# A change to a kernel

A Trainium2 kernel in Tile. Each change is traced through the code before it is run; then its result is given, and at the end why.

## The inputs

From the reference program:

~~~python
D_MODEL = 1024
BATCH = 1
SEQ = 512
DEPTH = 2
MLA_HEADS = 8
QK_NOPE_DIM = 64
QK_ROPE_DIM = 32
V_HEAD_DIM = 64
Q_LORA_RANK = 256
KV_LORA_RANK = 128
QK_HEAD_DIM = QK_NOPE_DIM + QK_ROPE_DIM
D_ATTN = MLA_HEADS * V_HEAD_DIM
ROPE_THETA = 10000.0
Q_BLOCK = 128
SSD_HEADS = 8
SSD_HEAD_DIM = 64
SSD_GROUPS = 2
SSD_STATE = 128
CONV_WIDTH = 4
CHUNK = 128
D_SSD = SSD_HEADS * SSD_HEAD_DIM
D_CONV = D_SSD + 2 * SSD_GROUPS * SSD_STATE
D_MIX = D_ATTN + D_SSD
D_IN = Q_LORA_RANK + KV_LORA_RANK + QK_ROPE_DIM + D_SSD + D_CONV + SSD_HEADS
D_FF = ((-(-8 * D_MODEL // 3) + 255) // 256) * 256
N_MOD = 6
EPS = 1e-6
kernel_name = "hymba_mla_ssd_adaln_block"
~~~

The reference program's inputs, by name, type and shape:

~~~text
x: float32 [1, 512, 1024]
c: float32 [1, 1024]
positions: int32 [1, 512]
norm1_w: float32 [2, 1024]
norm2_w: float32 [2, 1024]
w_ada: float32 [2, 1024, 6144]
b_ada: float32 [2, 6144]
w_in: float32 [2, 1024, 1960]
q_a_norm_w: float32 [2, 256]
w_q_up: float32 [2, 256, 768]
kv_a_norm_w: float32 [2, 128]
w_kv_up: float32 [2, 128, 1024]
q_nope_norm_w: float32 [2, 64]
q_pe_norm_w: float32 [2, 32]
k_nope_norm_w: float32 [2, 64]
k_pe_norm_w: float32 [2, 32]
conv_w: float32 [2, 4, 1024]
conv_b: float32 [2, 1024]
dt_bias: float32 [2, 8]
a_log: float32 [2, 8]
d_skip: float32 [2, 8]
ssd_norm_w: float32 [2, 512]
w_out: float32 [2, 1024, 1024]
w_gate_up: float32 [2, 1024, 5632]
w_down: float32 [2, 2816, 1024]
~~~

## The kernel

This version passes the check below. Parts that the changes do not touch are left out, as marked.

~~~python
from contextlib import ExitStack, contextmanager, nullcontext
import numpy as np
import concourse.bass as bass
import concourse.tile as tile
from concourse import mybir
from concourse._compat import with_exitstack
F32 = mybir.dt.float32
F32R = mybir.dt.float32r
BF16 = mybir.dt.bfloat16
I32 = mybir.dt.int32
AF = mybir.ActivationFunctionType
ALU = mybir.AluOpType
AX = mybir.AxisListType
PSUM = bass.MemoryType.PSUM
DRAM = bass.MemoryType.DRAM
PLAN = {
    'AD': 0x40220,
    'AGH': 1,
    'N': (5, 1),
    'NZ': (1, 0),
    'AP': (41, 27),
    'AS2': 8210,
    'WW': 18,
    'GE': (2, 2),
    'GS': (13, 2),
    'ZM': (0x1f1, 0xd7),
    'AU': 0xdf3,
    'GX': (13, 30),
    'ZL': (3, 4),
    'SA': (33, 55),
    'CP': (0x10, 0x7a),
# ... lines 32 to 43 left out
    'ON': (17, 55),
    'LT': (31, 7),
    'AM': (1, 0),
    'SD': (46, 25),
    'RX': (24, 21),
    'MP': (1, 1),
    'AR': (0x1, 0x1),
    'XL': (144, 88),
    'DD': (44, 4),
    'GL': (105, 20),
    'SM': (16, 42),
    'RD': (27, 22),
    'BD': (22, 45),
# ... lines 57 to 71 left out
P = 128
S = 512
D = 1024
KT = D // P
L = 2
H = 8
NOPE = 64
ROPE = 32
QKD = NOPE + ROPE
QR = 256
KVR = 128
NCH = S // P
DFF = 2816
FT = DFF // P
EPS = 1e-6
SCALE = QKD ** -0.5
MASKV = -3.0e38
B_IN, B_UP, B_OUT, B_GU, B_DN = 0, 16, 19, 27, 71
NBLK = 93
NR = 424
# ... lines 92 to 96 left out
MAGIC = 12582912.0
TWO_PI = 6.283185307179586
def _two_pi_parts():
    parts, rest = [], TWO_PI
    for n in (9, 20, 31):
        q = float(np.round(rest * 2.0 ** n) / 2.0 ** n)
        parts.append(q)
        rest -= q
    rest += 2.4492935982947064e-16
    parts.append(float(np.float32(rest)))
    return parts
HP = 400
FULL = slice(0, S)
HALVES = (slice(0, S // 2), slice(S // 2, S))
class Tensor:
    def __init__(self, tc):
        self.tc, self.pinned, self.now = tc, False, 0.0
    def _put(self, ins, t):
        if self.pinned:
            self.tc.keep_in_program_order(ins)
            self.now += t
    def matmul(self, out, lhsT, rhs, **kw):
        n = rhs.free_size() / 2400
        if lhsT.free_size() == 64:
            n *= 0.63
        self._put(self.tc.nc.tensor.matmul(out, lhsT, rhs, **kw), 4 * n if rhs.dtype == F32 else n)
    def transpose(self, out, in_, eye):
        self._put(self.tc.nc.tensor.transpose(out, in_, eye), 0.116)
class Kept:
    def __init__(self, tc, eng):
        self.tc, self.eng, self.kept = tc, eng, False
    def __getattr__(self, name):
        f = getattr(self.eng, name)
        def call(*args, **kw):
            i = f(*args, **kw)
            if self.kept:
                self.tc.keep_in_program_order(i)
            return i
        return call
INF = float("inf")
class Stream:
    def __init__(self, steps):
        self.steps = steps
        self.step()
    def step(self):
        self.ready = next(self.steps, None)
def drive(te, streams, back):
    te.pinned = True
    while streams:
        for s in streams + [back]:
            if s.ready is not None and s.ready() <= te.now:
                s.step()
                break
        else:
            te.now = min(s.ready() for s in streams + [back] if s.ready is not None)
            assert te.now < INF
        streams = [s for s in streams if s.ready is not None]
    te.pinned = False
@with_exitstack
def trunk(ctx, tc, xin, cin, pos, eye, consts, small, wada, ws, out):
    nc = tc.nc
    ve, se, ge = Kept(tc, nc.vector), Kept(tc, nc.scalar), nc.gpsimd
    te = Tensor(tc)
    cp = ctx.enter_context(tc.tile_pool(name="cp", bufs=1))
    wp = ctx.enter_context(tc.tile_pool(name="wp", bufs=3))
    tp = ctx.enter_context(tc.tile_pool(name="tp", bufs=3))
    dp = ctx.enter_context(tc.tile_pool(name="dp", bufs=1, space=DRAM))
    pools = {}
    def T(name, shape=None, dt=F32, tag="t", pool=tp, **k):
        return pool.tile(shape or [P, S], dt, name=name, tag=tag, **k)
    def tiny(name, n, bufs=2):
        return tp.tile([P, n], F32, name=name, tag="y" + name.split("_")[0], bufs=bufs)
    def bank(tag, name):
        return pools[tag].tile([P, S], F32, name=name, tag=tag)
    @contextmanager
    def psum(name, **tags):
        with ExitStack() as st:
            for t, n in tags.items():
                pools[t] = st.enter_context(tc.tile_pool(name=f"{name}{t}", bufs=n, space=PSUM, reuse_waits="tile"))
            yield
    ki = cp.tile([P, P], F32, name="ki")
    kc = cp.tile([P, NK], F32, name="kc")
    ones = cp.tile([P, P], F32, name="ones")
    cb = cp.tile([P, D], F32, name="cb")
    posi = cp.tile([P, NCH], I32, name="posi")
    xT = cp.tile([P, KT, S], F32, name="xT")
    sm = [cp.tile([P, NSM], F32, name=f"sm{l}") for l in range(L)]
    ident = ki
    def xload(sl):
        for k in range(0, KT, 2):
            nc.sync.dma_start(xT[:, k:k + 2, sl], xin[:, k:k + 2, sl])
# ... lines 188 to 196 left out
    eps = cp.tile([P, 1], F32, name="eps")
    ve.memset(eps, EPS)
    idb = cp.tile([P, P], BF16, name="idb")
    mkb = cp.tile([P, 4, P], BF16, name="mkb")
    cs2 = cp.tile([P, NCH, 2, 16], F32, name="cs2")
    sn2 = cp.tile([P, NCH, 2, 16], F32, name="sn2")
    def exp_ln_tables():
        tc.keep_in_program_order(nc.scalar.preload_act_table_set("natural_log_exp_and_others"))
    ang, kh = (cp.tile([P, NCH * 16], F32, name=n) for n in ("ang", "kh"))
# ... lines 206 to 213 left out
        ve.tensor_scalar(kk, kk, MAGIC, None, op0=ALU.subtract)
        ve.tensor_scalar(kh, kk, MAGIC * 2048.0, MAGIC * 2048.0, op0=ALU.add, op1=ALU.subtract)
        ve.tensor_tensor(kl, kk, kh, op=ALU.subtract)
        cs = _two_pi_parts()
# ... lines 218 to 221 left out
        ve.tensor_scalar(kk, kk, MAGIC, None, op0=ALU.subtract)
# ... lines 223 to 228 left out
        ve.tensor_tensor(ang, ang, kl, op=ALU.add)
        ve.tensor_scalar(ang, ang, pi, -pi, op0=ALU.min, op1=ALU.max)
    def sines():
        v4 = lambda t: t.rearrange("p (c f) -> p c f", f=16)
        se.activation(sn2[:, :, 0, :], v4(kh), AF.Sin, scale=-1.0)
        se.activation(sn2[:, :, 1, :], v4(kh), AF.Sin)
        se.activation(cs2[:, :, 0, :], v4(ang), AF.Sin)
    def wsplit(raw, name, n, eng=None):
        hi = wp.tile([P, 8, P], F32R, name=f"hi{name}", tag="hi")
        lo = wp.tile([P, 8, P], F32R, name=f"lo{name}", tag="lo")
        se.copy(hi[:, :n], raw[:, :n])
        (eng or ve).tensor_tensor(lo[:, :n], raw[:, :n], hi[:, :n].bitcast(F32), op=ALU.subtract)
        return hi, lo
    def slab(raw, src, name, n, eng=None):
        r2, hi, lo = (t.rearrange("p a b -> p (a b)")[:, 0:n] for t in (
            raw, wp.tile([P, 8, P], F32R, name=f"hi{name}", tag="hi"), wp.tile([P, 8, P], F32R, name=f"lo{name}", tag="lo")))
        nc.sync.dma_start(r2, src[:, 0:n])
        se.copy(hi, r2)
        (eng or ve).tensor_tensor(lo, r2, hi.bitcast(F32), op=ALU.subtract)
        return hi, lo
    def wraw(name):
        return wp.tile([P, 8, P], F32, name=f"raw{name}", tag="raw", bufs=3)
    def wload(l, b, n=8, dst=None, eng=None, scale=None):
        raw = wraw(f"{l}_{b}")
        nc.sync.dma_start(raw[:, :n], ws[l, b].rearrange("p (k m) -> p k m", m=P)[:, :n])
        if scale is not None:
            hi, lo = dst or (wp.tile([P, 8, P], F32R, name=f"{t}{l}_{b}", tag=t) for t in ("hi", "lo"))
            se.activation(hi, raw[:, :n], AF.Identity, scale=scale)
            ve.scalar_tensor_tensor(lo, raw[:, :n], scale, hi.bitcast(F32), op0=ALU.mult, op1=ALU.subtract)
            return hi, lo
        return wsplit(raw, f"{l}_{b}", n, eng)
    def mm3(ps, whi, wlo, xhi, xlo, start, stop, **kw):
        te.matmul(ps, whi, xhi, start=start, stop=False, **kw)
        te.matmul(ps, whi, xlo, start=False, stop=False, **kw)
        te.matmul(ps, wlo, xhi, start=False, stop=stop, **kw)
    def mmrow(ps, h, w, k, c):
        cs = slice(c * P, c * P + P)
        te.matmul(ps[:, 0:NR], h[0][:, k, cs], w[0], start=k == 0, stop=False)
        te.matmul(ps[:, 0:NR], h[1][:, k, cs], w[0], start=False, stop=False)
        te.matmul(ps[:, 0:NR], h[0][:, k, cs], w[1], start=False, stop=k == KT - 1)
    mods = [cp.tile([P, 48], F32, name=f"mods{l}") for l in range(L)]
    gn = [cp.tile([P, 16], F32, name=f"gn{l}") for l in range(L)]
# ... lines 271 to 284 left out
    def ada_fin(l, a, b):
        m = mods[l][:, a:b]
        ve.tensor_tensor(m, m, sm[l][:, C_BADA + a:C_BADA + b], op=ALU.add)
        if a // 8 in (1, 4):
            o = a % 8 + (0 if a // 8 == 1 else 8)
            nw = sm[l][:, C_N1 + o:C_N1 + o + b - a]
            ve.scalar_tensor_tensor(gn[l][:, o:o + b - a], m, 1.0, nw, op0=ALU.add, op1=ALU.mult)
    ada_q = []
    def ada_some(n, pool=None, pin=None):
        for _ in range(n):
            if ada_q:
                l, t = ada_q.pop(0)
                raw = None
                if pool is not None:
                    raw = pool.tile([P, 8, P], F32, name=f"rawa{l}_{t}", tag="rawa", bufs=2)
                ada1(l, t, raw, pin)
                if t % 8 == 7:
                    ada_fin(l, t - 7, t + 1)
# ... lines 303 to 305 left out
        se.activation(y, x, AF.Ln, scale=scale, bias=eps)
        se.activation(y, y, AF.Exp, scale=-0.5)
# ... lines 308 to 314 left out
        ve.scalar_tensor_tensor(y if out is None else out, a, 1.5, y, op0=ALU.add, op1=ALU.mult)
    class Norm:
        def __init__(self, l, which):
            self.l, self.which, self.nm = l, which, f"{l}{which}"
            self.acc = cp.tile([P, S], F32, name=f"acc{self.nm}", tag="acc")
        def add(self, k, sl, eng=None, first=None, last=None):
            x = xT[:, k, sl]
            if first if first is not None else k == 0:
                se.activation(self.acc[:, sl], x, AF.Square)
                return
            n = sl.stop - sl.start
            sq = T(f"sq{self.nm}{k}_{sl.start}")[:, 0:n]
            se.activation(sq, x, AF.Square)
            last = last if last is not None else k == KT - 1
            (ve if last else eng or ge).tensor_tensor(self.acc[:, sl], self.acc[:, sl], sq, op=ALU.add)
        def scale(self, sl, ps=None, rb=None):
            n = sl.stop - sl.start
            nm = f"{self.nm}_{sl.start}"
            if ps is None:
                ps = bank("ms", f"nst{nm}")
                te.matmul(ps[:, 0:n], ones, self.acc[:, sl], start=True, stop=True)
                rb = ps[:, n:2 * n]
            a = T(f"na{nm}")
            rsqrt(a[:, n:2 * n], ps[:, 0:n], 1.0 / D, nm, a[:, 0:n], rb)
            return rb
        def hidden(self, h, sl):
            self.apply(h, self.scale(sl), sl)
        def apply(self, h, rb, sl, ks=range(KT)):
            for k in ks:
                hid(self.l, self.which, h, k, rb, sl)
    def hid(l, which, h, k, rb, sl=slice(0, S), eng=None):
        o = 0 if which == 1 else 8
        so = (0 if which == 1 else 24) + k
        sh = mods[l][:, so:so + 1]
        hh, hl = h
        t = T(f"ht{l}{which}{k}_{sl.start}")
        n = sl.stop - sl.start
        ve.scalar_tensor_tensor(t[:, :n], xT[:, k, sl], gn[l][:, o + k:o + k + 1], rb[:, :n], op0=ALU.mult, op1=ALU.mult)
        se.activation(hh[:, k, sl], t[:, :n], AF.Identity, bias=sh)
        if eng is not None:
            u = T(f"hu{l}{which}{k}_{sl.start}")[:, :n]
            se.activation(u, t[:, :n], AF.Identity, bias=sh)
            return eng.tensor_tensor(hl[:, k, sl], u, hh[:, k, sl].bitcast(F32), op=ALU.subtract)
        return ve.scalar_tensor_tensor(hl[:, k, sl], t[:, :n], sh, hh[:, k, sl].bitcast(F32), op0=ALU.add, op1=ALU.subtract)
    hid_hl = (cp.tile([P, KT, S], F32R, name="hh"), cp.tile([P, KT, S], F32R, name="hl"))
    def split(hi, lo, src, eng=None):
        se.copy(hi, src)
        (eng or ve).tensor_tensor(lo, src, hi.bitcast(F32), op=ALU.subtract)
    def mtile(l, b, h, name, eng=None):
        hi, lo = wload(l, b, eng=eng)
        ps = bank("mm", name)
        for k in range(KT):
            mm3(ps, hi[:, k, :], lo[:, k, :], h[0][:, k, :], h[1][:, k, :], k == 0, k == KT - 1)
        return ps
    def mtiles_halves(l, bs, h, names):
        ws_ = [wload(l, b) for b in bs]
        pss = [bank("mm", n) for i, n in enumerate(names)]
        for sl in HALVES:
            for k in range(KT):
                for (hi, lo), ps in zip(ws_, pss):
                    mm3(ps[:, sl], hi[:, k, :], lo[:, k, :], h[0][:, k, sl], h[1][:, k, sl], k == 0, k == KT - 1)
        return pss
    def mixer(l, h, rows, first):
        s_ = sm[l]
        with tc.tile_pool(name=f"mx{l}", bufs=1) as mp:
            xbc = mp.tile([P, 8, S], F32, name=f"xbc{l}")
            qT = mp.tile([P, H, S], F32, name=f"qT{l}")
            kT = mp.tile([P, H, S], F32, name=f"kT{l}")
            v = mp.tile([P, NCH, S], F32, name=f"v{l}")
            mix = hid_hl
            nfirst = PLAN['N'][l]
            nz = PLAN['NZ'][l]
            zA = mp.tile([P, nz, S], F32, name=f"zA{l}") if nz else None
            zs = {8 + i: zA[:, i, :] for i in range(nz)}
            dtr = mp.tile([P, NCH, H], F32, name=f"dtr{l}")
            ard = dp.tile([4, 8 * P], F32, name=f"ard{l}", tag="ard")
            dt, acs, eacs, dec, cd = (mp.tile([P, 32], F32, name=f"{n}{l}") for n in ("dt", "acs", "eacs", "dec", "cd"))
            def decays():
                c8 = lambda t: t.rearrange("p (c h) -> p c h", h=H)
                tt = T(f"steps{l}")
                u, e_, w_, d_, z_, adt = (tt[:, 32 * i:32 * i + 32] for i in range(6))
                arT = tt[0:32, 192:192 + P]
                ve.tensor_tensor(c8(u), dtr, s_[:, C_DTB:C_DTB + H].unsqueeze(1).broadcast_to([P, NCH, H]), op=ALU.add)
                ve.scalar_tensor_tensor(e_, u, -1.0, u, op0=ALU.mult, op1=ALU.min)
                se.activation(e_, e_, AF.Exp)
                ve.tensor_scalar(w_, e_, 1.0, None, op0=ALU.add)
                ve.tensor_scalar(d_, w_, 1.0, None, op0=ALU.subtract)
                se.activation(w_, w_, AF.Ln)
                ve.tensor_scalar(z_, d_, 0.0, None, op0=ALU.is_equal)
                ve.tensor_tensor(d_, d_, z_, op=ALU.add)
                ve.tensor_tensor(w_, w_, z_, op=ALU.add)
                ve.reciprocal(d_, d_)
                ve.tensor_tensor(w_, w_, d_, op=ALU.mult)
                ve.tensor_tensor(w_, w_, e_, op=ALU.mult)
                ve.scalar_tensor_tensor(dt, u, 0.0, w_, op0=ALU.max, op1=ALU.add)
                se.activation(z_[:, 0:H], s_[:, C_AL:C_AL + H], AF.Exp)
                ve.scalar_tensor_tensor(c8(adt), c8(dt), -1.0, z_[:, 0:H].unsqueeze(1).broadcast_to([P, NCH, H]),
                                        op0=ALU.mult, op1=ALU.mult)
                yield after(0, PLAN['AP'][l])
                aps = bank("ms", f"aps{l}")
                te.matmul(aps[:, 0:32], tri, adt, start=True, stop=True)
                te.matmul(aps[:, 32:64], ones, adt, start=True, stop=True)
                te.matmul(aps[0:32, 64:64 + P], adt, tri, start=True, stop=True)
                ve.tensor_copy(acs, aps[:, 0:32])
                ve.tensor_tensor(dec, aps[:, 32:64], acs, op=ALU.subtract)
                ve.tensor_copy(arT, aps[0:32, 64:64 + P])
                se.activation(cd, aps[:, 32:64], AF.Exp)
                se.activation(dec, dec, AF.Exp)
                se.activation(eacs, acs, AF.Exp)
                nc.sync.dma_start(ard.rearrange("c (h s) -> (c h) s", h=8), arT)
            def after(t, d=0):
                t = (t or te.now) + d
                return lambda: t
            got = {"act": 0, "x": None, "z": None, "edge": True}
            nrm, kept = Norm(l, 2), {}
            def dense():
                tiles = [(t, B_IN + 4 + t) for t in range(nfirst, 12)]
                w = {}
                def load(i):
                    if i < len(tiles) and i not in w:
                        w[i] = wload(l, tiles[i][1], eng=ge if PLAN['ZM'][l] & 1 << tiles[i][0] else None)
                for i, (t, b) in enumerate(tiles):
                    got["edge"] = True
                    yield after(0) if t < 8 + nz else (lambda: 0 if "v" in got else INF)
                    got["edge"] = False
# ... lines 440 to 451 left out
                    else:
                        z = zs[t]
                        se.copy(z, ps)
                        e = T(f"ze{l}{t}")
                        se.activation(e, ps, AF.Exp, scale=-1.0)
                        se.activation(e, e, AF.Ln, bias=1.0)
                        se.activation(e, e, AF.Exp, scale=-1.0)
                        ge.tensor_tensor(z, z, e, op=ALU.mult)
                    if t == 7:
                        got["x"] = te.now + PLAN['GX'][l] / 10
                got["z"] = te.now + PLAN['ZL'][l]
                got["edge"] = True
                yield lambda: max(got.get((n, c), INF) for n in ("am", "sm") for c in range(2))
                for _ in out_proj(l, mix, nrm, HALVES[0], kept):
                    yield after(0)
            def silu(t):
                tc.keep_in_program_order(se.activation(t, t, AF.Silu))
                got["act"] = te.now + PLAN['SA'][l]/10 + t.free_size() / 1200
            def conv(t, ps):
                a = xbc[:, t, :]
                cw = lambda j: s_[:, C_CW + 4 * t + j:C_CW + 4 * t + j + 1]
                se.activation(a, ps, AF.Identity, bias=s_[:, C_CB + t:C_CB + t + 1], scale=cw(3))
                for j in (2, 1, 0):
                    d = 3 - j
                    if j == 2 and PLAN['CP'][l] & 1 << t:
                        y = T(f"cv{l}{t}")
                        se.activation(y, ps, AF.Identity, scale=cw(j))
                        ge.tensor_tensor(a[:, d:], a[:, d:], y[:, :S - d], op=ALU.add)
                        continue
                    ve.scalar_tensor_tensor(a[:, d:], ps[:, :S - d], cw(j), a[:, d:], op0=ALU.mult, op1=ALU.add)
            with tc.tile_pool(name=f"up{l}", bufs=2) as up, psum(f"u{l}", mm=2, ms=2, at=4):
                def one(name, shape, dt=F32):
                    return up.tile(shape, dt, name=f"{name}{l}", tag=name, bufs=1)
                rws = [up.tile([P, 2, NR], F32, name=f"rw{l}{i}", tag="row", bufs=3) for i in range(2)]
                lv, ly = one("lv", [P, 12]), one("ly", [P, 12])
                for c, ps in enumerate(rows()):
                    rw = rws[c // 2][:, c % 2, :]
                    (ve.tensor_copy if PLAN['RW'][l] & 1 << c else se.copy)(rw, ps[:, 0:NR])
                    jk = up.tile([P, S], F32, name=f"jl{l}{c}", tag="lsq", bufs=PLAN['LQ'])
# ... lines 491 to 494 left out
                for c in range(NCH):
# ... lines 496 to 499 left out
                    hi, lo = one(f"lh{c}", [P, 3 * P], F32R), one(f"ll{c}", [P, 3 * P], F32R)
                    split(hi, lo, tps[:, 0:3 * P])
                    lat.append((hi, lo))
                ksq = T(f"ksq{l}", [P, NCH, 32])
# ... lines 504 to 522 left out
                def rope(x, cw, sw, shape, name, re=ve):
                    a = T(f"rp{name}", [P] + shape)
                    cwb, swb = cw.broadcast_to([P] + shape), sw.broadcast_to([P] + shape)
                    re.tensor_tensor(a[:, :, 0:16], x[:, :, 16:32], swb[:, :, 0:16], op=ALU.mult)
                    re.tensor_tensor(a[:, :, 16:32], x[:, :, 0:16], swb[:, :, 16:32], op=ALU.mult)
                    re.tensor_tensor(x, x, cwb, op=ALU.mult)
                    re.tensor_tensor(x, x, a, op=ALU.add)
# ... lines 530 to 534 left out
                def up3(ps, c, i, w, gs, start, stop):
                    hi, lo = (t[:, i * P:i * P + P] for t in lat[c])
                    te.matmul(ps, hi, w[0][:, gs], start=start, stop=False)
                    te.matmul(ps, lo, w[0][:, gs], start=False, stop=False)
                    te.matmul(ps, hi, w[1][:, gs], start=False, stop=stop)
                def heads(src, dst, col, cs, nm):
                    for g in range(2):
                        tq = bank("ms", f"t{nm}{g}")
                        for j in range(4):
                            te.transpose(tq[0:QKD, j * P:j * P + P], src[:, 4 * g + j, :], ident)
                        d = dst[0:QKD, 4 * g:4 * g + 4, cs]
                        t4 = tq[0:QKD, :].rearrange("p (a b) -> p a b", b=P)
                        se.activation(d, t4, AF.Identity, scale=s_[0:QKD, col:col + 1])
                def kv_up(c):
                    cs = slice(c * P, c * P + P)
                    kr = up.tile([P, 2 * NR], F32, name=f"kr{l}{c}", tag="row", bufs=3)
# ... lines 551 to 567 left out
                def q_up(c):
                    cs = slice(c * P, c * P + P)
                    qr = up.tile([P, 2 * NR], F32, name=f"qr{l}{c}", tag="row", bufs=3)
# ... lines 571 to 623 left out
            with tc.tile_pool(name=f"s2{l}", bufs=2) as sp, psum(f"v{l}", ms=2, sc=2, pt=1, op=1, mm=2):
                zB = sp.tile([P, 4 - nz, S], F32, name=f"zB{l}", tag="zB", bufs=1)
                zs.update({8 + nz + i: zB[:, i, :] for i in range(4 - nz)})
                def bc(t, c):
                    return t[:, 8 * c:8 * c + 8].unsqueeze(2).broadcast_to([P, 8, 64])
                def v8(t):
                    return t.rearrange("p (h d) -> p h d", d=64)
                def chunk(c):
                    return slice(c * P, c * P + P)
# ... lines 633 to 635 left out
                def scores(c, h0, g):
# ... lines 637 to 641 left out
                    if c == 0:
                        te.matmul(sc, idb, mkb.rearrange("p a b -> p (a b)"), start=True, stop=True)
                    for e in range(g):
                        te.matmul(scv[:, e, :], qT[0:QKD, h0 + e, chunk(c)], kT[0:QKD, h0 + e, 0:n],
                                  start=c > 0, stop=c == 0, skip_group_check=c == 0)
                        if c > 0:
                            te.matmul(scv[:, e, n - P:n], idb, mkb[:, 0, :], start=False, stop=True)
                    nm = T(f"nm{l}{c}{h0}", [P, 4], tag="nm", bufs=4)
                    ve.tensor_reduce(nm[:, 0:g], scv, axis=AX.X, op=ALU.max, negate=True)
                    p = sp.tile([P, S], F32, name=f"p{l}{c}{h0}", tag="p", bufs=3)
                    for e in range(g):
                        se.activation(p[:, e * n:e * n + n], scv[:, e, :], AF.Exp, bias=nm[:, e:e + 1],
                                      accum_out=sums[c][:, h0 + e:h0 + e + 1])
                    probs[c, h0] = p
                def turn(c, h0, g):
                    p, m = probs[c, h0], g * (c + 1) * P
                    pt = bank("pt", f"pt{l}{c}{h0}")
                    for kb in range(m // P):
                        te.transpose(pt[:, kb * P:kb * P + P], p[:, kb * P:kb * P + P], ident)
                    pT = sp.tile([P, S], F32, name=f"pT{l}{c}{h0}", tag="pT", bufs=3)
                    (ve.tensor_copy if PLAN['PT'][l] & 1 << items.index((c, h0, g)) else se.copy)(pT[:, :m], pt[:, :m])
                    probs[c, h0] = pT
                def values(c, h0, g):
# ... lines 665 to 667 left out
                    for hp in range(h0 - h0 % 2, h0 + g, 2):
                        for kb in range(c + 1):
                            for hh in (hp, hp + 1):
                                pT, o = (probs[c, hh], 0) if g == 1 else (probs[c, h0], (hh - h0) * n)
                                te.matmul(ops[c][64 * (hh % 2):64 * (hh % 2) + 64, hp * 64:hp * 64 + P],
                                          v[:, kb, hh * 64:hh * 64 + 64], pT[:, o + kb * P:o + kb * P + P],
                                          start=kb == 0, stop=kb == c)
                    if h0 + g == H:
# ... lines 676 to 701 left out
                def norms():
                    for what, c in (("r", 0), ("r", 1), ("m", 0), ("r", 2), ("m", 1), ("r", 3), ("m", 2), ("m", 3)):
                        if what == "r":
# ... lines 705 to 708 left out
                            se.copy(wide.rearrange("p a (j d) -> p a j d", d=64),
                                    rs.rearrange("p (a j) -> p a j", j=2).unsqueeze(3).broadcast_to([P, 4, 2, 64]))
                            yield after(0, PLAN['RX'][l] / 10)
                            ps = bank("ms", f"rp{l}{c}")
                            for t in range(4):
                                te.transpose(ps[:, t * P:t * P + P], qT[:, t, chunk(c)], ident)
                            se.copy(r, ps.rearrange("p (a b) -> p a b", b=P))
                            got["r", c] = te.now
                        else:
                            yield lambda: got.get(("on", c), INF) if got["z"] else INF
                            split(mix[0][:, 0:4, chunk(c)], mix[1][:, 0:4, chunk(c)], on[c], ge if PLAN['MP'][l] else ve)
                            got["am", c] = te.now + PLAN['AM'][l] / 10
                ar, xdt, br, ys, state = {}, {}, {}, {}, {}
                def ssd_decay(c):
                    a = ar[c] = sp.tile([P, 8, P], F32, name=f"ar{l}{c}", tag="ar", bufs=1)
                    nc.sync.dma_start(a.rearrange("p h s -> p (h s)"), ard[c:c + 1, :].partition_broadcast(P))
                def ssd_decay2(c):
                    a = ar[c]
                    if c > 0:
                        for j in range(2):
                            pp = slice(64 * j, 64 * j + 64)
                            se.activation(xbc[pp, 4:8, chunk(c - 1)], a[pp, j:8:2, :], AF.Exp)
                    for hh in range(H):
                        ve.tensor_scalar(a[:, hh, :], a[:, hh, :], acs[:, 8 * c + hh:8 * c + hh + 1], 0.0,
                                         op0=ALU.subtract, op1=ALU.min)
                    se.activation(a, a, AF.Exp)
                def ssd_rows(c):
                    ps = bank("ms", f"xr{l}{c}")
                    for t in range(4):
                        te.transpose(ps[:, t * P:t * P + P], xbc[:, t, chunk(c)], ident)
                    xdt[c] = sp.tile([P, S], F32, name=f"xdt{l}{c}", tag="xdt", bufs=1)
                    ve.tensor_tensor(v8(xdt[c]), v8(ps), bc(dt, c), op=ALU.mult)
                def ssd_cb(c):
                    cs = chunk(c)
                    ps = bank("ms", f"cbp{l}{c}")
                    for g in range(2):
                        te.matmul(ps[:, g * P:g * P + P], xbc[:, 4 + g, cs], xbc[:, 6 + g, cs], start=True, stop=True)
                    if c < NCH - 1:
                        for g in range(2):
                            te.transpose(ps[:, 256 + g * P:256 + g * P + P], xbc[:, 4 + g, cs], ident)
                        br[c] = sp.tile([P, 256], F32, name=f"br{l}{c}", tag="br", bufs=1)
                    cbm = sp.tile([P, 2, P], F32, name=f"cbm{l}{c}", tag="cbm", bufs=1)
                    ve.tensor_tensor(cbm, ps[:, 0:256].rearrange("p (g s) -> p g s", g=2),
                                     tri.unsqueeze(1).broadcast_to([P, 2, P]), op=ALU.mult)
                    for g in range(2):
                        (ge if PLAN['AR'][l] & 1 << g else ve).tensor_tensor(ar[c][:, 4 * g:4 * g + 4], ar[c][:, 4 * g:4 * g + 4],
                                                        cbm[:, g:g + 1].broadcast_to([P, 4, P]), op=ALU.mult)
                    if c < NCH - 1:
                        se.copy(br[c], ps[:, 256:512])
                def ssd_diag(c):
                    ps = bank("ms", f"yps{l}{c}")
                    for hh in range(H):
                        te.matmul(ps[64 * (hh % 2):64 * (hh % 2) + 64, hh // 2 * P:hh // 2 * P + P],
                                  xdt[c][:, hh * 64:hh * 64 + 64], ar[c][:, hh, :], start=True, stop=True)
                    y = ys[c] = sp.tile([P, 4, P], F32, name=f"y{l}{c}", tag="y")
                    for t in range(4):
                        ve.scalar_tensor_tensor(y[:, t, :], xbc[:, t, chunk(c)], s_[:, C_DSK + t:C_DSK + t + 1],
                                                ps[:, t * P:t * P + P], op0=ALU.mult, op1=ALU.add)
                def ssd_carry(c):
                    ps = bank("ms", f"yo{l}{c}")
                    for t in range(4):
                        te.matmul(ps[:, t * P:t * P + P], state[c][:, t * P:t * P + P], xbc[:, 6 + t // 2, chunk(c)],
                                  start=True, stop=True)
                    y2 = T(f"y2{l}{c}", [P, 4, P])
                    ve.tensor_tensor(y2, ps.rearrange("p (a b) -> p a b", b=P), xbc[:, 4:8, chunk(c - 1)], op=ALU.mult)
                    ge.tensor_tensor(ys[c], ys[c], y2, op=ALU.add)
                def ssd_state(c):
                    xdd = sp.tile([P, S], F32, name=f"xdd{l}{c}", tag="xdd", bufs=1)
                    ge.tensor_tensor(v8(xdd), v8(xdt[c]), bc(dec, c), op=ALU.mult)
                    ps = bank("ms", f"sps{l}{c}")
                    for g in range(2):
                        te.matmul(ps[:, 256 * g:256 * g + 256], br[c][:, g * P:g * P + P],
                                  xdd[:, 256 * g:256 * g + 256], start=True, stop=True)
                    st = state[c + 1] = sp.tile([P, S], F32, name=f"st{l}{c}", tag="st")
                    if c == 0:
                        ve.tensor_copy(st, ps)
                    else:
                        ge.tensor_tensor(v8(st), v8(state[c]), bc(cd, c), op=ALU.mult)
                        ve.tensor_tensor(st, st, ps, op=ALU.add)
                def gate(c):
                    y, cs = ys[c], chunk(c)
                    for i, (z, a, b) in enumerate(((zA, 0, nz), (zB, nz, 4))):
                        if b > a:
                            (ge if PLAN['GE'][l] & 1 << i else ve).tensor_tensor(y[:, a:b], y[:, a:b], z[:, :, cs], op=ALU.mult)
                    se.activation(xbc[:, 0:4, cs], y, AF.Square)
                    sq = xbc[:, 0:4, cs].rearrange("p (g u) s -> p u g s", u=2)
                    (ge if PLAN['GS'][l] & 1 << c else ve).tensor_tensor(sq[:, 0], sq[:, 0], sq[:, 1], op=ALU.add)
                def finish(c):
                    y, cs = ys[c], chunk(c)
                    ps = bank("ms", f"gn{l}{c}")
                    sq = xbc[:, 0:4, cs].rearrange("p (g u) s -> p u g s", u=2)
                    te.matmul(ps[:, 0:256], ones, sq[:, 0], start=True, stop=True)
                    r, w = T(f"gr{l}{c}"), T(f"gw{l}{c}", [P, 4, P])
                    rsqrt(r[:, 256:512], ps[:, 0:256], 1.0 / 256, f"g{l}{c}", r[:, 0:256])
                    for t in range(4):
                        ve.scalar_tensor_tensor(w[:, t, :], y[:, t, :], s_[:, C_SNW + t:C_SNW + t + 1],
                                                r[:, 256 + t // 2 * P:256 + t // 2 * P + P], op0=ALU.mult, op1=ALU.mult)
                    split(mix[0][:, 4:8, cs], mix[1][:, 4:8, cs], w, ge)
                def states():
                    yield lambda: INF if got["x"] is None else got["x"]
                    silu(xbc)
                    exp_ln_tables()
                    yield after(0, PLAN['XL'][l] / 10)
                    d = te.now + PLAN['DD'][l] / 10
                    ssd_decay(0)
                    ssd_decay2(0)
                    for c in range(NCH):
                        ssd_rows(c)
                        r = te.now
                        if c > 0:
                            yield lambda: INF if got["z"] is None else max(got["z"], y)
                            gate(c - 1)
                            y = te.now + PLAN['GL'][l]/10
                        yield after(d)
                        ssd_cb(c)
                        b = te.now
                        if c > 0:
                            yield after(y)
                            finish(c - 1)
                            got["sm", c - 1] = te.now + PLAN['SM'][l] / 10
                        yield after(max(r + PLAN['RD'][l] / 10, b + PLAN['BD'][l] / 10))
                        ssd_diag(c)
                        y = te.now + PLAN['YD'][l] / 10
                        if c < NCH - 1:
                            d = te.now + PLAN['DD'][l] / 10
                            ssd_decay(c + 1)
                        if c > 0:
                            yield after(st)
                            ssd_carry(c)
                            y = te.now + PLAN['YC'][l] / 10
                        if c < NCH - 1:
                            ssd_decay2(c + 1)
                            yield after(r + PLAN['RS'][l] / 10)
                            ssd_state(c)
                            st = te.now + PLAN['ST'][l] / 10
                            yield after(0)
                    c = NCH - 1
                    yield after(y)
                    gate(c)
                    yield after(te.now, PLAN['GL'][l]/10)
                    finish(c)
                got["v"] = True
                pace = PLAN['PACE'][l] / 100
                sts = [Stream(states()), Stream(norms()), Stream(attention())]
                drive(te, [sts[int(i)] for i in f"{PLAN['OR'][l]:03}"], back)
                while back.ready is not None:
                    back.step()
        return mix, nrm, {m: kept[m] for m in list(kept)[-3:]}
    def out_proj(l, mix, nrm, sl, kept):
        n = sl.stop - sl.start
        old = list(kept)
        for i, m in enumerate(old + [m for m in range(KT) if m not in old]):
            if m not in kept:
                kept[m] = wload(l, B_OUT + m, eng=ge if (PLAN['OB'][l] if sl.start else PLAN['OA'][l]) & 1 << i else None)
            hi, lo = kept[m]
            nm = f"ops{l}{m}_{sl.start}"
# ... lines 865 to 867 left out
            for k in range(KT):
                mm3(ps, hi[:, k, :], lo[:, k, :], mix[0][:, k, sl], mix[1][:, k, sl], k == 0, k == KT - 1)
                if k < KT - 1:
                    yield
# ... lines 872 to 875 left out
    def ffn(l, h):
        with tc.tile_pool(name=f"ff{l}", bufs=1) as fp:
            ah = fp.tile([P, FT, S], F32R, name=f"ah{l}")
            al = fp.tile([P, FT, S], F32R, name=f"al{l}")
# ... lines 880 to 883 left out
            def gu(i):
                return pre[i] if i < nh else mtile(l, B_GU + i, h, f"gup{l}{i}", ge if PLAN['FW'][l] & 1 << i % 4 else None)
            for f in range(FT):
                sg = T(f"sg{l}{f}")
# ... lines 888 to 898 left out
            def blk(n):
                if n // 8 not in cur:
                    cur[n // 8] = wload(l, B_DN + n // 8, eng=ge if PLAN['FD'][l] & 1 << n // 8 % 4 else None)
                hi, lo = cur[n // 8]
                return hi[:, n % 8, :], lo[:, n % 8, :]
            nrm = Norm(l + 1, 1) if l + 1 < L else None
            def down(ps, m, sl, ks):
                for k in ks:
                    hi, lo = blk(m * FT + k)
                    mm3(ps, hi, lo, ah[:, k, sl], al[:, k, sl], k == 0, k == FT - 1)
            def add(ps, m, sl):
                x = xT[:, m, sl]
                ve.scalar_tensor_tensor(x, ps, mods[l][:, 40 + m:41 + m], x, op0=ALU.mult, op1=ALU.add)
                if nrm is None:
                    nc.sync.dma_start(out[:, m, sl], x)
# ... lines 914 to 941 left out
    for l in range(L):
        if l == 0:
            with tc.tile_pool(name="s0", bufs=6) as s0, psum("s", ms=1, st=NCH + NC0):
                sps = [bank("st", f"st{i}") for i in range(NCH + NC0)]
                nst = bank("ms", "nst0")
                def warm(n):
                    for _ in range(n):
                        te.matmul(sps[-1][:, 0:P], ones, ones, start=True, stop=True)
                nrm = Norm(0, 1)
                rs0 = s0.tile([P, S], F32, name="rs0", bufs=1)
                h = hid_hl
                wk0 = ws[0, 0:7].rearrange("b p m -> (b p m)").rearrange("(k p m) -> k p m", p=P, m=7 * P)
                def squares(sl):
                    sq = s0.tile([P, KT, S // 2], F32, name=f"sq01{sl.start}", tag="sq", bufs=2)
                    for k in range(0, KT, 2):
                        x = xT[:, k:k + 2, sl]
                        if sl.start and k > 2:
                            ve.tensor_tensor(sq[:, k:k + 2], x, x, op=ALU.mult)
                        else:
                            se.activation(sq[:, k:k + 2], x, AF.Square)
                    return sq
                def stat(sl, sq):
                    for k in range(KT):
                        te.matmul((nst if sl.start else sps[-2])[:, 0:S // 2], ones, sq[:, k], start=k == 0, stop=k == KT - 1)
                def scale(sl):
                    nrm.scale(sl, nst if sl.start else sps[-2], rs0[:, sl])
                nw1 = sm[0][:, C_N1:C_N1 + 8]
                gb = s0.tile([P, 8], F32, name="gb", bufs=1)
                def load(k):
                    for t in (8 + k, k):
                        ada1(0, t, s0.tile([P, 8, P], F32, name=f"raws{t}", tag="raws"))
                        m = mods[0][:, t:t + 1]
                        if t < 8:
                            ve.tensor_tensor(m, m, sm[0][:, C_BADA + t:C_BADA + t + 1], op=ALU.add)
                        else:
                            ve.scalar_tensor_tensor(gn[0][:, k:k + 1], m, nw1[:, k:k + 1], gb[:, k:k + 1], op0=ALU.mult, op1=ALU.add)
                    return slab(wraw(f"k{k}"), wk0[k], f"k{k}", NS0)
                def mms(k, w, sl):
                    hi, lo = w
                    for c in range(sl.start // P, sl.stop // P):
                        mmrow(sps[c], h, (hi[:, 0:NR], lo[:, 0:NR]), k, c)
                    for i in range(NC0):
                        cs = slice(NR + i * P, NR + i * P + P)
                        mm3(sps[NCH + i][:, sl], hi[:, cs], lo[:, cs], h[0][:, k, sl], h[1][:, k, sl],
                            k == 0 and sl.start == 0, k == KT - 1, skip_group_check=True)
# ... lines 987 to 1017 left out
            def rows():
                return sps[:NCH]
            def first(t):
                return sps[NCH + t] if t < NC0 else mtile(0, B_IN + 4 + t, h, f"wps0{t}", eng=ge)
        else:
            def rows():
                pss = [bank("at", f"rps{l}{c}") for c in range(NCH)]
                sl = [slab(wraw(f"r{l}{j}"), ws[l, j], f"r{l}{j}", 2 * NR, ge) for j in range(3)]
                def run(j, cs):
                    for i in range(2):
                        for c in cs:
                            mmrow(pss[c], h, [t[:, i * NR:i * NR + NR] for t in sl[j]], 2 * j + i, c)
# ... lines 1030 to 1037 left out
            def first(t):
                return mtile(l, B_IN + 4 + t, h, f"wps{l}{t}", eng=ge)
        mix, nrm, kept = mixer(l, h, rows, first)
# ... lines 1041 to 1068 left out
    def cols(v):
        return v.reshape(-1, P).T
# ... lines 1071 to 1097 left out
        def mt(w):
            k, m = w.shape
            return w.reshape(k // P, P, m // P, P).transpose(2, 1, 0, 3)
# ... lines 1101 to 1123 left out
def kernel(**inputs):
# ... lines 1125 to 1128 left out
    for name, a in _pack(inputs):
        arrays[name] = a
        args.append(nc.dram_tensor(name, a.shape, mybir.dt.from_np(a.dtype), kind="ExternalInput").ap())
    args.append(nc.dram_tensor("out", (P, KT, S), F32, kind="ExternalOutput").ap())
# ... lines 1133 to 1138 left out
~~~

## The check

Each version is built for the chip and then run in the instruction-level simulator with its race detector on. The run must end, and the outputs must be finite and agree with the reference within bounds. A version can fail by a data race, a semaphore race, a deadlock, NaN or inf, wrong values, a read of memory that it has not written, or a refusal by the build. The simulator fills memory that was never written with NaN and refuses most reads of bytes that still belong to an earlier tile. Tile gives a tile its slot at its first write; tiles of one tag take their slots in the order in which the code first writes them, while other ready work may be reordered; a deadlock over slots is found when the kernel is built.

## Change 1, to the kernel above

~~~diff
--- before.py
+++ after.py
@@ -14,15 +14,13 @@
 PSUM = bass.MemoryType.PSUM
 DRAM = bass.MemoryType.DRAM
 PLAN = {
-    'AD': 0x40220,
+    'AD': 0,
     'AGH': 1,
     'N': (5, 1),
     'NZ': (1, 0),
     'AP': (41, 27),
     'AS2': 8210,
     'WW': 18,
-    'GE': (2, 2),
-    'GS': (13, 2),
     'ZM': (0x1f1, 0xd7),
     'AU': 0xdf3,
     'GX': (13, 30),
@@ -47,7 +45,6 @@
     'SD': (46, 25),
     'RX': (24, 21),
     'MP': (1, 1),
-    'AR': (0x1, 0x1),
     'XL': (144, 88),
     'DD': (44, 4),
     'GL': (105, 20),
@@ -388,7 +385,7 @@
             zs = {8 + i: zA[:, i, :] for i in range(nz)}
             dtr = mp.tile([P, NCH, H], F32, name=f"dtr{l}")
             ard = dp.tile([4, 8 * P], F32, name=f"ard{l}", tag="ard")
-            dt, acs, eacs, dec, cd = (mp.tile([P, 32], F32, name=f"{n}{l}") for n in ("dt", "acs", "eacs", "dec", "cd"))
+            dt, acs, nacs, dec, dtd, cd = (mp.tile([P, 32], F32, name=f"{n}{l}") for n in ("dt", "acs", "nacs", "dec", "dtd", "cd"))
             def decays():
                 c8 = lambda t: t.rearrange("p (c h) -> p c h", h=H)
                 tt = T(f"steps{l}")
@@ -416,11 +413,12 @@
                 te.matmul(aps[:, 32:64], ones, adt, start=True, stop=True)
                 te.matmul(aps[0:32, 64:64 + P], adt, tri, start=True, stop=True)
                 ve.tensor_copy(acs, aps[:, 0:32])
+                ve.tensor_scalar(nacs, acs, -1.0, None, op0=ALU.mult)
                 ve.tensor_tensor(dec, aps[:, 32:64], acs, op=ALU.subtract)
                 ve.tensor_copy(arT, aps[0:32, 64:64 + P])
                 se.activation(cd, aps[:, 32:64], AF.Exp)
                 se.activation(dec, dec, AF.Exp)
-                se.activation(eacs, acs, AF.Exp)
+                ve.tensor_tensor(dtd, dt, dec, op=ALU.mult)
                 nc.sync.dma_start(ard.rearrange("c (h s) -> (c h) s", h=8), arT)
             def after(t, d=0):
                 t = (t or te.now) + d
@@ -718,7 +716,7 @@
                             yield lambda: got.get(("on", c), INF) if got["z"] else INF
                             split(mix[0][:, 0:4, chunk(c)], mix[1][:, 0:4, chunk(c)], on[c], ge if PLAN['MP'][l] else ve)
                             got["am", c] = te.now + PLAN['AM'][l] / 10
-                ar, xdt, br, ys, state = {}, {}, {}, {}, {}
+                ar, xdt, xdd, br, ys, state = {}, {}, {}, {}, {}, {}
                 def ssd_decay(c):
                     a = ar[c] = sp.tile([P, 8, P], F32, name=f"ar{l}{c}", tag="ar", bufs=1)
                     nc.sync.dma_start(a.rearrange("p h s -> p (h s)"), ard[c:c + 1, :].partition_broadcast(P))
@@ -728,16 +726,18 @@
                         for j in range(2):
                             pp = slice(64 * j, 64 * j + 64)
                             se.activation(xbc[pp, 4:8, chunk(c - 1)], a[pp, j:8:2, :], AF.Exp)
+                    ve.tensor_tensor(a, a, acs[:, 8 * c:8 * c + 8].unsqueeze(2).broadcast_to([P, 8, P]), op=ALU.min)
                     for hh in range(H):
-                        ve.tensor_scalar(a[:, hh, :], a[:, hh, :], acs[:, 8 * c + hh:8 * c + hh + 1], 0.0,
-                                         op0=ALU.subtract, op1=ALU.min)
-                    se.activation(a, a, AF.Exp)
+                        se.activation(a[:, hh, :], a[:, hh, :], AF.Exp, bias=nacs[:, 8 * c + hh:8 * c + hh + 1])
                 def ssd_rows(c):
                     ps = bank("ms", f"xr{l}{c}")
                     for t in range(4):
                         te.transpose(ps[:, t * P:t * P + P], xbc[:, t, chunk(c)], ident)
                     xdt[c] = sp.tile([P, S], F32, name=f"xdt{l}{c}", tag="xdt", bufs=1)
                     ve.tensor_tensor(v8(xdt[c]), v8(ps), bc(dt, c), op=ALU.mult)
+                    if c < NCH - 1:
+                        xdd[c] = sp.tile([P, S], F32, name=f"xdd{l}{c}", tag="xdd", bufs=1)
+                        ve.tensor_tensor(v8(xdd[c]), v8(ps), bc(dtd, c), op=ALU.mult)
                 def ssd_cb(c):
                     cs = chunk(c)
                     ps = bank("ms", f"cbp{l}{c}")
@@ -751,8 +751,8 @@
                     ve.tensor_tensor(cbm, ps[:, 0:256].rearrange("p (g s) -> p g s", g=2),
                                      tri.unsqueeze(1).broadcast_to([P, 2, P]), op=ALU.mult)
                     for g in range(2):
-                        (ge if PLAN['AR'][l] & 1 << g else ve).tensor_tensor(ar[c][:, 4 * g:4 * g + 4], ar[c][:, 4 * g:4 * g + 4],
-                                                        cbm[:, g:g + 1].broadcast_to([P, 4, P]), op=ALU.mult)
+                        ve.tensor_tensor(ar[c][:, 4 * g:4 * g + 4], ar[c][:, 4 * g:4 * g + 4],
+                                         cbm[:, g:g + 1].broadcast_to([P, 4, P]), op=ALU.mult)
                     if c < NCH - 1:
                         se.copy(br[c], ps[:, 256:512])
                 def ssd_diag(c):
@@ -771,28 +771,26 @@
                                   start=True, stop=True)
                     y2 = T(f"y2{l}{c}", [P, 4, P])
                     ve.tensor_tensor(y2, ps.rearrange("p (a b) -> p a b", b=P), xbc[:, 4:8, chunk(c - 1)], op=ALU.mult)
-                    ge.tensor_tensor(ys[c], ys[c], y2, op=ALU.add)
+                    ve.tensor_tensor(ys[c], ys[c], y2, op=ALU.add)
                 def ssd_state(c):
-                    xdd = sp.tile([P, S], F32, name=f"xdd{l}{c}", tag="xdd", bufs=1)
-                    ge.tensor_tensor(v8(xdd), v8(xdt[c]), bc(dec, c), op=ALU.mult)
                     ps = bank("ms", f"sps{l}{c}")
                     for g in range(2):
                         te.matmul(ps[:, 256 * g:256 * g + 256], br[c][:, g * P:g * P + P],
-                                  xdd[:, 256 * g:256 * g + 256], start=True, stop=True)
+                                  xdd[c][:, 256 * g:256 * g + 256], start=True, stop=True)
                     st = state[c + 1] = sp.tile([P, S], F32, name=f"st{l}{c}", tag="st")
                     if c == 0:
                         ve.tensor_copy(st, ps)
                     else:
-                        ge.tensor_tensor(v8(st), v8(state[c]), bc(cd, c), op=ALU.mult)
+                        ve.tensor_tensor(v8(st), v8(state[c]), bc(cd, c), op=ALU.mult)
                         ve.tensor_tensor(st, st, ps, op=ALU.add)
                 def gate(c):
                     y, cs = ys[c], chunk(c)
                     for i, (z, a, b) in enumerate(((zA, 0, nz), (zB, nz, 4))):
                         if b > a:
-                            (ge if PLAN['GE'][l] & 1 << i else ve).tensor_tensor(y[:, a:b], y[:, a:b], z[:, :, cs], op=ALU.mult)
+                            ve.tensor_tensor(y[:, a:b], y[:, a:b], z[:, :, cs], op=ALU.mult)
                     se.activation(xbc[:, 0:4, cs], y, AF.Square)
                     sq = xbc[:, 0:4, cs].rearrange("p (g u) s -> p u g s", u=2)
-                    (ge if PLAN['GS'][l] & 1 << c else ve).tensor_tensor(sq[:, 0], sq[:, 0], sq[:, 1], op=ALU.add)
+                    ve.tensor_tensor(sq[:, 0], sq[:, 0], sq[:, 1], op=ALU.add)
                 def finish(c):
                     y, cs = ys[c], chunk(c)
                     ps = bank("ms", f"gn{l}{c}")
@@ -803,7 +801,7 @@
                     for t in range(4):
                         ve.scalar_tensor_tensor(w[:, t, :], y[:, t, :], s_[:, C_SNW + t:C_SNW + t + 1],
                                                 r[:, 256 + t // 2 * P:256 + t // 2 * P + P], op0=ALU.mult, op1=ALU.mult)
-                    split(mix[0][:, 4:8, cs], mix[1][:, 4:8, cs], w, ge)
+                    split(mix[0][:, 4:8, cs], mix[1][:, 4:8, cs], w)
                 def states():
                     yield lambda: INF if got["x"] is None else got["x"]
                     silu(xbc)
~~~

### Trace

1. The hunks in order.
- PLAN: `'AD'` goes from 0x40220 to 0; keys `'GE'`, `'GS'`, `'AR'` are removed.
- `mixer` tiles in pool `mp`: `eacs` goes, `nacs` and `dtd` arrive, each [128, 32] F32.
- `decays`: new VectorE writes `nacs = -acs` and `dtd = dt * dec`; the `eacs` Exp goes.
- New dict `xdd`.
- `ssd_decay2`: eight `tensor_scalar` plus one Exp become one broadcast min plus eight Exp with a pointer bias, on tag "ar" (bufs=1).
- `ssd_rows`: for c < 3 allocates tag "xdd" (bufs=1) and writes it from PSUM tag "ms".
- `ssd_cb`, `ssd_carry`, `ssd_state`, `gate`, `finish`: GpSimd ops move to VectorE; `ssd_state` loses its own `xdd` tile and reads `xdd[c]`.

2. PLAN keys. Do the removed keys leave a reader behind? The printed uses are `PLAN['GE']` and `PLAN['GS']` in `gate` and `PLAN['AR']` in `ssd_cb`, and the diff deletes all three. No printed line reads `'AD'`; its reader is left out. The one printed use of `eacs` is the deleted write.

3. Space. `mp` gains one tile net, 32 × 4 = 128 bytes per partition. Tag "xdd" keeps shape [128, 512] F32 and bufs=1, so 2048 bytes in `sp` as before. No PSUM tile is added. The growth is small and the total cannot be formed from the printed lines.

4. `nacs` and `dtd`: who writes them before the first read? `ve.tensor_scalar(nacs, acs, -1.0, None, op0=ALU.mult)` follows `ve.tensor_copy(acs, aps[:, 0:32])` and covers all 32 columns. `ve.tensor_tensor(dtd, dt, dec, op=ALU.mult)` is traced after `se.activation(dec, dec, AF.Exp)`, so it reads the exponentiated `dec`, with Tile placing the ScalarE to VectorE wait on tile `dec`. `dt` was written before the `yield` by `scalar_tensor_tensor(dt, u, 0.0, w_, ...)`. The lines that run `decays()` are left out. Both new writes lie between the writes of `acs` and of `ard` in the same stretch with no yield, and `ssd_decay(0)` reads `ard`, so any trace that has `ard` written has both.

5. The decay arithmetic. Old: exp(min(a − acs, 0)). New: `a = min(a, acs)`, then exp(1 · a + nacs). The Trainium skill, "ScalarE: Activation LUTs", states that scale and bias are applied as one fused multiply-add with a single rounding, and that the bias may be a [128, 1] pointer. With scale 1 this is fl(min(a, acs) − acs). Where a ≥ acs it is exactly 0; elsewhere it equals fl(a − acs). Negation is exact. The argument never exceeds 0, so can Exp overflow? It cannot; results lie in [0, 1]. The page's warning about table sets concerns the function, which remains Exp.

6. Indices in `ssd_decay2`. `acs[:, 8 * c:8 * c + 8].unsqueeze(2).broadcast_to([P, 8, P])` gives element [p, hh, s] = acs[p, 8c + hh], the column the old scalar took. c = 0: columns 0..7; c = 1: 8..15; c = 3: 24..31, inside 32. The bias `nacs[:, 8 * c + hh:8 * c + hh + 1]` runs over the same columns, last 31. Both inputs of the min are SBUF and start at partition 0.

7. Does the min overwrite `a` before the raw values are used? For c > 0, `se.activation(xbc[pp, 4:8, chunk(c - 1)], a[pp, j:8:2, :], AF.Exp)` reads raw `a` and is traced before the min. Tile tracks that write-after-read on tile `ar[c]`. The chain is DMA, ScalarE reads, VectorE min, ScalarE Exp per head, then the multiplies of `ssd_cb`, each linked through the one tile.

8. The value of `xdd`. Old: (x · dt) · dec. New: `ve.tensor_tensor(v8(xdd[c]), v8(ps), bc(dtd, c), op=ALU.mult)` = x · (dt · dec). This differs by one fp32 rounding order. `bc(dtd, c)` takes columns 8c..8c+7, at most 16..23 for c = 2, broadcast to [128, 8, 64], matching `v8`. The four transposes t = 0..3 fill all 512 columns of `ps`. The Trainium skill, "PSUM — Partial Sum Buffer", allows VectorE at most one tensor input from PSUM; here `ps` is the one, `dtd` and the output are SBUF. The neighbour on VectorE is the `xdt` multiply reading the same bank, on the same engine, so no two engines meet there.

9. Readers of `xdd[c]`. It is written under `if c < NCH - 1`, c = 0, 1, 2. `ssd_state(c)` is called under the same condition in `states`. At c = 3 neither occurs, so the dict lookup always finds its key.

10. The single slot of tag "xdd": can the earlier write close a cycle? Trace order in `states`: `ssd_rows(0)` writes xdd0; `ssd_cb(0)`, `ssd_diag(0)`, `ssd_decay2(1)`; `ssd_state(0)` reads xdd0 in two matmuls; `ssd_rows(1)` writes xdd1; `ssd_state(1)`; `ssd_rows(2)` writes xdd2; `ssd_state(2)`. Each tile's last reader precedes the next tile's first write. The write of xdd1 waits for the matmuls into `sps0`, which need `br[0]`, xdd0 and an "ms" slot, all produced or freed by instructions traced earlier.

11. Tag "ms" (bufs=2). `xr{c}` is now held until the `xdd` write. Take c = 1, other streams aside: sps0, xr1, cbp1, gn0, yps1, yo1, sps1. gn0 needs a slot while xr1 and cbp1 are the latest. xr1 is freed after the xdd1 write, which needs only the `sps0` matmuls, and TensorE is pinned in trace order with those ahead of the xr1 transposes. c = 2 repeats this with sps1 ahead of xr2. For c = 0 the "xdd" slot is fresh in `sp`. Banks taken in `norms` are read by `se.copy(r, ...)` in the step that writes them. Every wait points backwards in trace order.

12. The engine moves. All ops moved in the hunks are `tensor_tensor` on F32 SBUF inputs starting at partition 0, legal on VectorE. `ar` multiply: g = 0 and 1 cover heads 0..3 and 4..7. In `ssd_state` for c = 1, 2, `st` of tag "st" takes the pool's two slots: st1 is written from st0, st2 from st1 after `ssd_carry(1)` and `ssd_state(1)` finished reading st0. The scale by `cd` and the add of `ps` are now back to back on VectorE, a same-engine read-after-write that the skill's "VectorE: DVE Perf Modes" says needs a semaphore; Tile derives it from tile `st`. `split(..., w)` falls to `(eng or ve)`, whose write to the F32R `lo` tile is the default path written in `split` itself, reading `hi` after `se.copy(hi, src)`.

13. Removed blocks. The GpSimd `xdd` multiply read `xdt[c]` and `dec`. Without it `xdt[c]` is freed after `ssd_diag(c)`, still traced before `ssd_rows(c + 1)`. No manual semaphore goes with any removed line.

14. Weighing. No step found a fault. The riskiest new access is the earlier write of `xdd[c]` into a one-slot tag while an "ms" bank is held; `ssd_state(c)` standing before `ssd_rows(c + 1)` in `states` closes it. What remains open is the unprinted reader of `'AD'`, any unprinted use of the removed names, and the exact space margin. The version is expected to pass.

Verdict before the run: it passes the check (chance of passing: 85 in 100).

### Result

The version passed the check. It also gave the right result on a Trainium2 chip.

## Why change 1 passed

A near version produced NaN or inf:

~~~text
NonfiniteError: dt.float32@ar12_7051_set+640:[[1024, 128], [1, 128]]_acted has 14 nonfinite elements, 0.08544921875%
~~~

From that version to this one:

~~~diff
--- before.py
+++ after.py
@@ -727,4 +727,5 @@
                             pp = slice(64 * j, 64 * j + 64)
                             se.activation(xbc[pp, 4:8, chunk(c - 1)], a[pp, j:8:2, :], AF.Exp)
+                    ve.tensor_tensor(a, a, acs[:, 8 * c:8 * c + 8].unsqueeze(2).broadcast_to([P, 8, P]), op=ALU.min)
                     for hh in range(H):
                         se.activation(a[:, hh, :], a[:, hh, :], AF.Exp, bias=nacs[:, 8 * c + hh:8 * c + hh + 1])
@@ -751,6 +752,6 @@
                                      tri.unsqueeze(1).broadcast_to([P, 2, P]), op=ALU.mult)
                     for g in range(2):
-                        ve.scalar_tensor_tensor(ar[c][:, 4 * g:4 * g + 4], ar[c][:, 4 * g:4 * g + 4], 1.0,
-                                                cbm[:, g:g + 1].broadcast_to([P, 4, P]), op0=ALU.min, op1=ALU.mult)
+                        ve.tensor_tensor(ar[c][:, 4 * g:4 * g + 4], ar[c][:, 4 * g:4 * g + 4],
+                                         cbm[:, g:g + 1].broadcast_to([P, 4, P]), op=ALU.mult)
                     if c < NCH - 1:
                         se.copy(br[c], ps[:, 256:512])
~~~

The exposed place is the new Exp in `ssd_decay2`, `se.activation(a[:, hh, :], a[:, hh, :], AF.Exp, bias=nacs[...])`, which computes exp(a − acs). By the code, `adt` is never positive, so `acs` falls along a chunk, and a − acs is positive wherever the broadcast column holds a larger cumulative sum than the partition's own. The old code clamped with `op1=ALU.min` against 0.0 ahead of Exp. Here `ve.tensor_tensor(a, a, acs[...], op=ALU.min)` does so, and the argument never exceeds 0.

The near version lacks that line and clamps to 1.0 only later, in `ssd_cb`, after Exp has run. Its message names `ar12`, the tile of l = 1, c = 2, at offset 640 = 5 × 128, the slice hh = 5, with the suffix `_acted`, which points to that Exp's output. It counts 14 of 128 × 128 = 16384 elements, 0.0854%, likely inf from fp32 overflow. The rule comes from the message: a nonfinite activation result fails where it is written, whatever clamp follows. No chip run of the near version is shown; its later min would likely have mapped inf to 1.0.

The trace in hindsight. Step 5 decided it: the min ahead of Exp keeps the argument at or below 0, and step 7 fixed its place after the raw reads of `a`.

Steps 2, 3 and 4 rested on left-out lines: the reader of `'AD'`, the space total, the driver of `decays()`. The pass settles these, and step 8's rounding change.

To carry over. When a subtract-and-clamp ahead of an Exp is folded into the activation's bias, check that the clamp still acts on the input. A clamp placed after the Exp lets positive arguments overflow in the activation's output, which the check refuses.
